# A change to a kernel

A Trainium2 kernel in raw Bass. Each change is traced through the code before it is run; then its result is given, and at the end why.

## The inputs

From the reference program:

~~~python
D_MODEL = 1024
BATCH = 1
SEQ = 512
DEPTH = 1
GRID_W = 64
N_MEM = 256
HEAD_DIM = 64
MIX_WIDTH = D_MODEL
POOL_WIDTH = MIX_WIDTH // 4
POOL_WINDOWS = (2, 4, 8, 16)
POOL_GROUP = POOL_WIDTH // len(POOL_WINDOWS)
MLSTM_WIDTH = MIX_WIDTH // 4
MLSTM_HEADS = MLSTM_WIDTH // HEAD_DIM
MLSTM_CHUNK = 128
MLSTM_CONV = 5
ATTN_Q_WIDTH = MIX_WIDTH // 2
ATTN_Q_HEADS = ATTN_Q_WIDTH // HEAD_DIM
ATTN_KV_HEADS = ATTN_Q_HEADS // 4
ATTN_KV_WIDTH = ATTN_KV_HEADS * HEAD_DIM
Q_BLOCK = 128
ROPE_THETA = 10000.0
IN_SPLITS = (POOL_WIDTH, MLSTM_WIDTH, MLSTM_WIDTH, MLSTM_WIDTH, MLSTM_WIDTH,
             2 * MLSTM_HEADS, 2 * MLSTM_HEADS, ATTN_Q_WIDTH, ATTN_KV_WIDTH, ATTN_KV_WIDTH)
IN_COLS = sum(IN_SPLITS)
CA_HEADS = 4
CA_WIDTH = D_MODEL // 2
CA_HEAD_DIM = CA_WIDTH // CA_HEADS
N_EXPERTS = 16
EC_CAPACITY_FACTOR = 2
D_FF_EXPERT = 2 * D_MODEL
EPS = 1e-6
F32 = jnp.float32
CTX_LEN = 256
MLA_HEADS = 8
MLA_NOPE = 64
MLA_ROPE = 32
MLA_V = 64
Q_LORA = 256
KV_LORA = 128
def setup_inputs(seed=0):
    out = dict(first_inputs(seed))
    for name, value in second_inputs(seed + 1).items():
        if name != "x":
            out[name + "_2"] = value
    return out
def setup_inputs(seed=0):
    import zlib
    import numpy as np
    out = dict(_drawn_inputs(seed))
    spreads = {}
    factors = {'mlstm_norm_g': 3.433,
     'q_norm_g': 8.0,
     'k_norm_g': 8.0,
     'norm_mem_g': 5.406,
     'ctx_2': 5.752,
     'b_mod_2': 8.0,
     'norm_g_2': 8.0,
     'g_cq_2': 8.0,
     'w_uq_2': 5.453,
     'g_ckv_2': 8.0,
     'rpb_2': 55.545}
    for name, (base, spread) in spreads.items():
        noise = np.random.default_rng([zlib.crc32(name.encode()), seed]).standard_normal(out[name].shape)
        drawn = base * np.exp(spread * noise) if base else spread * noise
        out[name] = jnp.asarray(drawn.astype(out[name].dtype))
    for name, factor in factors.items():
        out[name] = (out[name] * factor).astype(out[name].dtype)
    return out
~~~

## The kernel

This version passes the check below. Parts that the changes do not touch are left out, as marked.

~~~python
import math
from contextlib import ExitStack
import numpy as np
import concourse.bass as bass
from concourse import mybir
F32 = mybir.dt.float32
F32R = mybir.dt.float32r
ACT = mybir.ActivationFunctionType
ALU = mybir.AluOpType
AX = mybir.AxisListType.X
P = 128
D = 1024
KD = D // P
S = 512
# ... lines 15 to 28 left out
CA_H, CA_HD = 4, 128
# ... lines 30 to 36 left out
MLA_H, NOPE, ROPE = 8, 64, 32
QK_MLA = NOPE + ROPE
Q_LORA, KV_LORA = 256, 128
NA_H, NA_KR, NA_KC = 8, 8, 16
ROPE_THETA = 10000.0
BANK = 512
NBANK = 8
SLOT = 4096
# ... lines 45 to 83 left out
    def at(self, g):
        return self.psum[:, g % NBANK, :]
    def acquire(self, pe, g):
        if g >= NBANK:
            pe.wait_ge(self.free_sem[g % NBANK], g // NBANK)
    def filled(self, ins, g):
        ins.then_inc(self.full_sem[g % NBANK], 1)
    def full(self, eng, g):
        eng.wait_ge(self.full_sem[g % NBANK], g // NBANK + 1)
    def release(self, ins, g):
        ins.then_inc(self.free_sem[g % NBANK], 1)
    def drained(self, eng, g):
        eng.wait_ge(self.free_sem[g % NBANK], g // NBANK + 1)
def build(nc, a, out):
    ctx = ExitStack()
    pe, act, dve, pool, sp = nc.tensor, nc.scalar, nc.vector, nc.gpsimd, nc.sync
    with ctx:
        sems = {}
        def sem(name):
            if name not in sems:
                sems[name] = ctx.enter_context(nc.semaphore(name))
            return sems[name]
        def sb(name, cols, parts=P):
            return ctx.enter_context(nc.sbuf_tensor(name, [parts, cols], F32))
        psum = ctx.enter_context(nc.psum_tensor("psum", [P, NBANK, BANK], F32))
        B = Banks(nc, ctx, psum)
        ring_at = -(-nc.sbuf_base // 32) * 32
        ring = sb("ring", NSLOT * SLOT)
        x_flat = sb("x_res", T * D)
        hn_flat = sb("hn", T * D)
        W = sb("work_area", 10304)
        x_at = 4 * NSLOT * SLOT + ring_at
        hn_at, W_at = x_at + 4 * T * D, x_at + 8 * T * D
        def rounded(name, o, *dims, base=ring_at):
            return nc.alloc_sbuf_tensor_at(name, [P, *dims], F32R, offset=base + 4 * o)
        const = sb("const_sb", C_COS + NTOK)
        fill = sb("fill", 240)
        small = sb("small", SMALL)
# ... lines 122 to 129 left out
        def cut(base, o, *dims, parts=P):
            n = int(np.prod(dims))
            v = base[0:parts, o:o + n]
            if len(dims) == 2:
                v = v.rearrange("p (a b) -> p a b", a=dims[0])
            if len(dims) == 3:
                v = v.rearrange("p (a b c) -> p a b c", a=dims[0], b=dims[1])
            return v
        def slot(s):
            return ring[:, s * SLOT:(s + 1) * SLOT]
        ident = const[:, C_ID:C_ID + P]
# ... lines 141 to 154 left out
        stat = sm(64)
# ... lines 156 to 167 left out
        def link(ins):
            n_dve[0] += 1
            ins.then_inc(dve_step, 1)
            dve.wait_ge(dve_step, n_dve[0])
# ... lines 172 to 177 left out
        blk_lo = [rounded(f"block_lo{i}", i * SLOT, SLOT) for i in range(2)]
        w_hi = rounded("w_hi", 2 * SLOT, KD, BANK)
        w_in = [cut(slot(i), 0, KD, BANK) for i in (0, 1, 1, 0)]
# ... lines 181 to 183 left out
        ca_wkv = ring[:, 4 * SLOT:6 * SLOT].rearrange("p (k c) -> p k c", k=KD)
        mem = cut(slot(6), 0, 2, D)
        memT = cut(slot(6), 2048, KD, N_MEM)
        kT_ca = cut(W, 0, CA_H, N_MEM)
        v_ca = cut(W, 1024, 2, CA_H * CA_HD)
        hT, hT_lo = cut(slot(7), 0, KD, S), rounded("hT_lo", 7 * SLOT, KD, S)
        hT_hi = rounded("hT_hi", 3 * SLOT, KD, S)
        four = 4 * SLOT
# ... lines 192 to 224 left out
        gate_row = W[:, 9264:9264 + D]
        w_mod = [slot(i)[:, 0:3 * D] for i in (0, 1, 2, 3, 2, 3, 2, 3)]
        mod_sum = [W[:, 2048:2048 + 3 * D], W[:, 5120:5120 + 2 * D]]
        gate_lin = [W[0:1, 7168 + j * BANK:7168 + (j + 1) * BANK] for j in range(2)]
        sq_q = cut(ring, four, T, AT_H, HD)
        w_out = ring[:, 0:2 * SLOT].rearrange("p (k c) -> p k c", k=KD)
        ca_wq = cut(slot(2), 0, KD, CA_H * CA_HD)
        ca_wo = cut(slot(3), 0, CA_H, D)
        rope_t = [cut(W, 9264 + i * 256, AT_H, HD // 2) for i in range(2)]
        p_at = [slot(6)[:, 2048 + i * S:2048 + (i + 1) * S] for i in range(4)]
# ... lines 235 to 241 stand in the diff
        top8 = W[0:N_EXP, 4096:4096 + CAP]
        ctx_n = cut(W, 4160, 2, D)
        hcT = cut(W, 6656, KD, CTX)
        xsT = cut(W, 0, KD, P)
        silu_g = cut(W, 1024, 2, BANK)
        hid = cut(W, 2048, 2, BANK)
# ... lines 248 to 253 left out
        h2T, h2_lo = cut(slot(3), 0, KD, S), rounded("h2_lo", 3 * SLOT, KD, S)
        h2_hi = rounded("h2_hi", 4 * SLOT, KD, S)
        hc_lo = rounded("hc_lo", 5 * SLOT, KD, CTX)
        hc_hi = rounded("hc_hi", 5 * SLOT + 2048, KD, CTX)
        ckv_hi = rounded("ckv_hi", 2 * SLOT + 2048, KD, 160)
        cq_hi = rounded("cq_hi", 2 * SLOT, KD, Q_LORA)
        part_hi = rounded("part_hi", 2 * SLOT, 4, KD, P)
        square_junk, dve_junk = slot(6)[:, 0:D], slot(6)[:, D:2 * D]
        g_row = slot(6)[:, 2048:2048 + D]
        oaT = cut(slot(6), 0, 4, S)
        kT_mla = cut(ring, 6 * SLOT + 2048, MLA_H, NTOK, parts=QK_MLA)
        q_tok = cut(slot(2), 0, T, MLA_H, QK_MLA)
        ckv = cut(hn_flat, 0, KT2, KV_LORA + ROPE)
# ... lines 267 to 278 left out
        kbT = cut(ring, 6 * SLOT + 2048, 4, NTOK)
        vb = cut(ring, 6 * SLOT + 5120, KT2, NA_H * HD)
# ... lines 281 to 283 left out
        woa, woa_lo = cut(ring, 6 * SLOT + 2048, 4, D), rounded("woa_lo", 6 * SLOT + 2048, 4, D)
        wob, wob_lo = cut(slot(3), 0, 4, D), rounded("wob_lo", 3 * SLOT, 4, D)
        wab_hi = [rounded(f"wab_hi{i}", 6144 + i * 1024, 4, 2 * P, base=W_at) for i in range(2)]
        oa_hi, oa_lo = rounded("oa_hi", 0, 4, S, base=hn_at), rounded("oa_lo", 6 * SLOT, 4, S)
        ob_hi, ob_lo = rounded("ob_hi", 7 * SLOT + 2048, 4, S), rounded("ob_lo", 2048, 4, S, base=hn_at)
        yT, yT_lo = cut(W, 2048, KD, S), rounded("yT_lo", 2048, KD, S, base=W_at)
        sgb, yT_hi = cut(slot(5), 0, KD, S), rounded("yT_hi", 5 * SLOT, KD, S)
# ... lines 291 to 295 left out
        g_fin = W[:, D:2 * D]
        na_dram = nc.dram_tensor("na_scratch", [NA_H * (2 * NA_KR - 1), GRID_W, GRID_W], F32, kind="Internal").ap()
        def copy(eng, o, i, scale=None, bias=None):
            if eng is act:
# ... lines 300 to 304 left out
                return act.activation(o, i, ACT.Identity, **kw)
            if scale is None and bias is None:
                return dve.tensor_copy(o, i)
            if scale is None:
                return dve.tensor_scalar(o, i, bias, None, ALU.add)
# ... lines 310 to 315 stand in the diff
            squared, mean_ready, root_ready = sem("rows_squared"), sem("mean_ready"), sem("root_ready")
            norms[0] += 1
            norms[1] += tiles
            turn, rows = norms
            def on_act(junk=None):
# ... lines 321 to 324 left out
                act.activation(rt, ms, ACT.Sqrt).then_inc(root_ready, 1)
# ... lines 326 to 333 left out
        def add_norm(groups, src, dst, mark, arrived=None):
# ... lines 335 to 338 left out
            ss, ms, rt, rs = (stat[:, i * 8:i * 8 + T] for i in range(4))
            def on_act():
                for t in range(T):
# ... lines 342 to 347 left out
                    act.activation(rt[:, t:t + 1], ms[:, t:t + 1], ACT.Sqrt).then_inc(root_ready, 1)
            def on_dve():
                for t in range(T):
                    for n, g in enumerate(groups[2 * t:2 * t + 2]):
                        o = x_sb[:, t, n * BANK:(n + 1) * BANK]
# ... lines 353 to 355 left out
                    dve.tensor_scalar(ms[:, t:t + 1], ss[:, t:t + 1], 1.0 / D, EPS, ALU.mult, ALU.add).then_inc(mean_ready, 1)
# ... lines 357 to 360 left out
        def three_passes(g, o, w, x, weights_move=False):
            pairs = []
            for k in range(w[0].shape[1]):
                (wh, wl), (xh, xl) = ([half[:, k, :] for half in v] for v in (w, x))
                for a_, b_ in ((wh, xh), (wh, xl), (wl, xh)):
                    pairs.append((b_, a_) if weights_move else (a_, b_))
            B.filled(product(g, o, pairs), g)
        def turn_tiles(groups, src, mark, tiles=range(T)):
            for t, half in ((t, half) for t in tiles for half in range(2)):
# ... lines 370 to 372 left out
                for k in range(4):
                    ins = pe.transpose(B.at(g)[:, k * P:(k + 1) * P], src[:, t, (4 * half + k) * P:(4 * half + k + 1) * P], ident)
# ... lines 375 to 388 left out
        def transpose_rows(groups, src, tiles):
            per = BANK // (tiles * P)
            for i, g in enumerate(groups):
                B.acquire(pe, g)
                for k in range(i * per, (i + 1) * per):
                    for t in range(tiles):
                        o = ((k - i * per) * tiles + t) * P
                        ins = pe.transpose(B.at(g)[:, o:o + P], src[:, t, k * P:(k + 1) * P], ident)
                B.filled(ins, g)
        def drain_rows(eng, groups, tiles, dst, scale=None, bias=None):
            per = BANK // (tiles * P)
# ... lines 400 to 424 left out
        def attention(name, heads, segs, q_at, k_at, v_at, dv, pbuf, ptbuf, o_out, ready, bias=None, besides={}):
# ... lines 426 to 431 left out
            tmp_max = lambda i: stat[:, 32 + 2 * (i % 4):34 + 2 * (i % 4)]
            neg_max = lambda i: stat[:, 40 + i % 4:41 + i % 4]
            sums = lambda i: stat[:, 44 + 2 * (i % 4):46 + 2 * (i % 4)]
            recip = lambda i: stat[:, 52 + 2 * (i % 4):54 + 2 * (i % 4)]
            turned = lambda c, j: ptbuf[(c % sets) * len(heads[0]) + j]
            last_out = gid["O", len(heads) - 1][0]
            def on_pe():
                for s, n in ready:
                    pe.wait_ge(s, n)
                for kind, i in order:
# ... lines 442 to 447 left out
                    elif kind == "T":
                        pe.wait_ge(normed, i + 1)
                        for n, g in enumerate(gs):
                            B.acquire(pe, g)
                            for kt in range(4 * n, min(4 * n + 4, nkt)):
                                ins = pe.transpose(B.at(g)[:, (kt % 4) * P:(kt % 4 + 1) * P],
                                                   pbuf[i % np_][:, kt * P:(kt + 1) * P], ident)
# ... lines 455 to 466 left out
            def on_act():
                for kind, i in order:
# ... lines 469 to 485 left out
                    elif kind == "T":
# ... lines 487 to 489 left out
                        for n, g in enumerate(gs):
                            m = min(4, nkt - 4 * n)
                            B.full(act, g)
                            B.release(act.activation(turned(c, j)[:, 4 * n:4 * n + m, qt * P:(qt + 1) * P],
                                                     B.at(g)[:, 0:m * P].rearrange("p (k q) -> p k q", k=m),
                                                     ACT.Identity), g)
# ... lines 496 to 539 left out
        g_columns = B.take(1)
        hn_mix = sem("hn_mix")
        norm1_act, norm1_dve = add_norm([], x_sb, hn, hn_mix, arrived=[sem("x_in0"), sem("x_in1")])
# ... lines 543 to 546 left out
        def first_turns_pe():
            pe.wait_ge(sem("const_in"), 16)
# ... lines 549 to 586 left out
        in_parts = [(0, c * P, P, c * P, None) for c in range(4)]
# ... lines 588 to 590 left out
        in_rounded, in_split = sem("in_rounded"), sem("in_split")
        hT_split = sem("hT_split")
        def round_in_part(i):
            b, c, n, o, used = in_parts[i]
# ... lines 595 to 597 left out
            act.activation(w_hi[:, :, o:o + n], w_in[b][:, :, c:c + n], ACT.Identity).then_inc(in_rounded, 1)
        def rest_of_in_parts(lo, hi):
            for i in range(lo, hi):
                b, c, n, o, _ = in_parts[i]
                pool.wait_ge(in_rounded, i + 1)
                pool.tensor_tensor(w_in_lo[b][:, :, c:c + n], w_in[b][:, :, c:c + n],
                                   w_hi[:, :, o:o + n].bitcast(F32), ALU.subtract).then_inc(in_split, 1)
        def in_part(i):
            b, c, n, o, _ = in_parts[i]
            pe.wait_ge(in_split, i + 1)
# ... lines 608 to 619 left out
        def hT_split_act():
            for g in g_h1:
                B.drained(act, g)
            act.activation(hT_hi[:], hT, ACT.Identity).then_inc(sem("hT_rounded"), 1)
        def hT_split_dve():
            dve.wait_ge(sem("hT_rounded"), 1)
            B.full(dve, g_gate[0])
            dve.tensor_tensor(hT_lo[:], hT, hT_hi[:].bitcast(F32), ALU.subtract).then_inc(hT_split, 1)
# ... lines 628 to 641 left out
        def gate_act():
            g = g_gate[0]
            B.full(act, g)
            B.drained(act, g_columns[0])
            act.activation(gi, B.at(g)[0:8, :], ACT.Identity, bias=gate_bias[:, 0:1])
            B.release(copy(act, gf, B.at(g)[64:72, :], None, gate_bias[:, 1:2]), g)
        def project_act():
# ... lines 649 to 657 left out
            for t, g in enumerate(g_akv):
                B.full(act, g)
                act.activation(ak[:, t], B.at(g)[:, 0:128].rearrange("p (h d) -> p h d", h=2),
                               ACT.Identity).then_inc(sem("ak"), 1)
# ... lines 662 to 678 left out
        def pool_dve():
# ... lines 680 to 689 left out
            for c, lo, hi, s in ((0, 0, 64, p1[0:64, 0, w]), (0, 64, 128, p2[64:128, 0, w]),
                                 (1, 0, 64, p3[0:64, w]), (1, 64, 128, p1[64:128, 1, w])):
                link(dve.tensor_tensor(d_pool[lo:hi, c, :], s, inv_n[lo:hi, c, :], ALU.mult))
                dve.tensor_tensor(d_pool[lo:hi, c, :], d_pool[lo:hi, c, :], upad[lo:hi, c, w],
                                  ALU.subtract).then_inc(sem("pooled"), 1)
# ... lines 695 to 747 left out
        def gate_columns_act():
# ... lines 749 to 751 left out
            act.activation(gcols[:, 0:2], v[:, 0:2], ACT.Identity).then_inc(sem("gate_columns"), 1)
# ... lines 753 to 763 left out
        def silu_c_act():
            B.drained(act, g_columns[0])
# ... lines 766 to 884 left out
        def mlstm_act():
            act.wait_ge(sem("gate_columns"), 1)
            for h in range(ML_H):
                for d, g in enumerate(g_mm[h]):
# ... lines 889 to 894 left out
                    for i in range(T):
                        o = slice(i * P, S) if d == 0 else slice(0, (i + 1) * P)
# ... lines 897 to 901 left out
        def mlstm_values_act(h):
            for d, g in enumerate(g_mo[h]):
                B.full(act, g)
                v = B.at(g)[:, 0:T * V_MOVE].rearrange("p (t e) -> p t e", t=T)
                act.activation((hsum, htmp)[d][:, :, h, :], v[:, :, 0:HD], ACT.Identity).then_inc(sem("ml_values"), 1)
                B.release(act.activation(ml_den[:, 0, d, :, h], v[:, :, HD], ACT.Identity), g)
# ... lines 908 to 910 left out
        def mlstm_pool():
            for h in range(ML_H):
                for d in range(2):
# ... lines 914 to 916 left out
                    pool.affine_select(out=v, in_=v, pattern=[[0, T], [sign, P]], compare_op=ALU.is_ge, fill=0.0,
                                       base=0, channel_multiplier=-sign).then_inc(sem(f"ml_masked{d}"), 1)
        def mlstm_weights_dve(h):
            for d in range(2):
                dve.wait_ge(sem(f"ml_masked{d}"), h + 1)
                for i, g in enumerate(g_ms[h]):
                    o = slice(i * P, S) if d == 0 else slice(0, (i + 1) * P)
# ... lines 924 to 947 left out
        def mlstm_norm_pool():
# ... lines 949 to 959 left out
            rs = stat[:, 16:32].rearrange("p (t h) -> p t h", t=T).unsqueeze(3).to_broadcast([P, T, ML_H, HD])
            pool_link(pool.tensor_tensor(hsum, hsum, rs, ALU.mult))
            pool.tensor_tensor(flat, flat, sig_o, ALU.mult).then_inc(sem("y_mlstm"), 1)
        def mlstm_mean_dve():
            dve.wait_ge(sem("ml_squares"), 1)
            link(dve.tensor_reduce(stat[:, 0:16].rearrange("p (t h) -> p t h", t=T), htmp, AX, ALU.add))
            dve.tensor_scalar(stat[:, 16:32], stat[:, 0:16], 1.0 / HD, EPS, ALU.mult, ALU.add).then_inc(sem("head_means"), 1)
        def mlstm_root_act():
            act.wait_ge(sem("head_means"), 2)
            act.activation(stat[:, 0:16], stat[:, 16:32], ACT.Sqrt).then_inc(sem("head_roots"), 1)
        def mlstm_recip_dve():
            dve.wait_ge(sem("head_roots"), 2)
            dve.reciprocal(stat[:, 16:32], stat[:, 0:16]).then_inc(sem("ml_recip"), 1)
        def mlstm_out_pe():
            pe.wait_ge(sem("y_mlstm"), 1)
            transpose_rows(g_mlT, hsum.rearrange("p t h d -> p t (h d)"), T)
        def mlstm_out_drain(eng):
            drain_rows(eng, g_mlT, T, ymixT[:, 2:4, :])
        def rope_pairs(v, heads):
# ... lines 979 to 982 left out
            for t in range(T):
# ... lines 984 to 987 left out
                link(dve.tensor_tensor(even[:, t], even[:, t], t1, ALU.subtract))
# ... lines 989 to 994 left out
        def heads_dve():
# ... lines 996 to 998 left out
            for v, heads, gn, o, name in head_groups:
                sq = sq_q[:, :, 0:heads, :]
                link(dve.tensor_tensor(sq, v, v, ALU.mult))
                link(dve.tensor_reduce(stat[:, o:o + T * heads].rearrange("p (t h) -> p t h", t=T), sq, AX, ALU.add))
            means = stat[:, 0:N_HEAD_ROWS]
# ... lines 1004 to 1007 left out
            for v, heads, gn, o, name in head_groups:
                rs = stat[:, o:o + T * heads].rearrange("p (t h) -> p t h", t=T).unsqueeze(3).to_broadcast([P, T, heads, HD])
# ... lines 1010 to 1015 left out
        def heads_act():
            act.wait_ge(sem("head_means"), 1)
            means = stat[:, 0:N_HEAD_ROWS]
            act.activation(means, means, ACT.Sqrt).then_inc(sem("head_roots"), 1)
        def heads_pe():
            pe.wait_ge(sem("roped"), 1)
            for i, g in enumerate(g_qT):
                B.acquire(pe, g)
                for t in range(T):
                    ins = pe.transpose(B.at(g)[:, t * P:(t + 1) * P], aq[:, t, 2 * i:2 * i + 2, :].rearrange("p g d -> p (g d)"), ident)
# ... lines 1026 to 1029 left out
            for t in range(T):
                ins = pe.transpose(B.at(g)[:, t * P:(t + 1) * P], ak[:, t].rearrange("p h d -> p (h d)"), ident)
# ... lines 1032 to 1039 left out
        half = lambda h: slice((h // 4) * HD, (h // 4 + 1) * HD)
        attn_pe, attn_act, attn_dve, g_attn_end = attention(
# ... lines 1042 to 1046 left out
        g_mlT = B.take(2)
        g_out1 = B.take(2 * T)
        def add_product_pe(groups, lhs, rhs, chunks):
            for i, g in enumerate(groups):
                t, n = i // 2, i % 2
                B.acquire(pe, g)
                B.filled(product(g, B.at(g), [(lhs(k)[:, t * P:(t + 1) * P], rhs(k)[:, n * BANK:(n + 1) * BANK])
                                              for k in range(chunks)]), g)
        def out1_pe():
            pe.wait_ge(sem("w_out_in"), 16 * 3)
            for g in (*g_pool, *g_mlT, g_attn_end):
                B.drained(pe, g)
            add_product_pe(g_out1, lambda k: ymixT[:, k, :], lambda k: w_out[:, k, :], KD)
        hn_mem = sem("hn_mem")
        norm2_act, norm2_dve = add_norm(g_out1, x_sb, hn_ca, hn_mem)
        g_gate_row = B.take(2)
        g_mod = B.take(1)
        g_h2 = B.take(KD)
        g_modT = B.take(1)
        g_qca = B.take(CA_H)
        def qca_pe():
            pe.wait_ge(sem("ca_wq_in"), 16)
            for g in g_h2:
                B.drained(pe, g)
            for h, g in enumerate(g_qca):
                B.acquire(pe, g)
                B.filled(product(g, B.at(g), [(ca_wq[:, k, h * CA_HD:(h + 1) * CA_HD], hT[:, k, :]) for k in range(KD)]), g)
# ... lines 1074 to 1092 stand in the diff
        g_logitT = B.take(1)
        g_h3 += B.take(2)
        hn_ctx = sem("hn_ctx")
        normc_act, normc_dve = rms_rows(ctx_n, ctx_n, 2, D, hn_ctx)
        hT_junk = cut(W, 6656, 2, D)
# ... lines 1098 to 1102 left out
        def route_pe():
# ... lines 1104 to 1118 left out
            for t in range(T):
                ins = pe.transpose(B.at(g)[:, t * N_EXP:(t + 1) * N_EXP], logitsT[:, t * P:(t + 1) * P], ident[0:N_EXP, 0:N_EXP])
# ... lines 1121 to 1124 left out
            for t in range(T):
                ins = pe.transpose(B.at(g)[0:N_EXP, t * P:(t + 1) * P], aff[:, t, :], ident)
# ... lines 1127 to 1131 left out
            for t in range(T):
                ins = pe.transpose(B.at(g)[:, t * N_EXP:(t + 1) * N_EXP], slotT[:, t * P:(t + 1) * P], ident[0:N_EXP, 0:N_EXP])
# ... lines 1134 to 1149 left out
        def route_dve():
# ... lines 1151 to 1157 left out
            link(dve.tensor_reduce(stat[:, 32:36], v, AX, ALU.max))
            B.release(dve.tensor_tensor(aff, v, stat[:, 32:36].unsqueeze(2).to_broadcast([P, T, N_EXP]), ALU.subtract), g)
            dve.wait_ge(sem("exp_logits"), 1)
            link(dve.tensor_reduce(stat[:, 36:40], aff, AX, ALU.add))
            link(dve.reciprocal(stat[:, 40:44], stat[:, 36:40]))
            dve.tensor_tensor(aff, aff, stat[:, 40:44].unsqueeze(2).to_broadcast([P, T, N_EXP]), ALU.mult).then_inc(sem("aff"), 1)
# ... lines 1164 to 1176 left out
            B.release(dve.tensor_scalar(slot_of, B.at(g)[:, 0:T * N_EXP].rearrange("p (t e) -> p t e", t=T), 1.0, None,
                                        ALU.subtract), g)
# ... lines 1179 to 1192 left out
            q = i - KD
            return w_down[bass.ds(expert, 1), q * 512:(q + 1) * 512, :].rearrange("e (j p) d -> p (e j) d", p=P)
        def piece_target(s, i):
            return slot(s) if i < KD else slot(s).rearrange("p (j d) -> p j d", j=4)
# ... lines 1197 to 1203 stand in the diff
                    sp.dma_start(ctx_n, a["ctx_2"][0].rearrange("(t p) d -> p t d", p=P)).then_inc(sem("ctx_in"), 16)
                for i in slots:
                    load_piece(0, i, i)
            with sp.Fori(0, PAIRS - 1) as p:
                for n in range(AHEAD, PIECES + AHEAD):
# ... lines 1209 to 1222 left out
        def experts_pe():
            for g in before_experts:
                B.drained(pe, g)
            with pe.Fori(0, PAIRS) as p:
# ... lines 1227 to 1234 left out
                for t in range(T):
                    ins = pe.transpose(psum[:, 7, t * P:(t + 1) * P], selg[:, t, :], ident)
# ... lines 1237 to 1239 left out
                for e in range(2):
                    for k in range(KD):
                        w = piece(12 * e + k, p)
                        for c in range(4):
                            for h in range(2):
                                ins = pe.matmul(psum[h * 64:(h + 1) * 64, c, :], xsT[:, k, e * CAP:(e + 1) * CAP],
                                                w[:, (2 * c + h) * BANK:(2 * c + h + 1) * BANK],
                                                start=(k == 0), stop=(k == KD - 1), skip_group_check=True)
                        ins.then_inc(slot_free[(12 * e + k) % NSLOT], 1)
                    for b in range(2):
                        pe.wait_ge(hid_ready, 4 * p + 2 * e + b + 1)
                        for j in range(4):
                            ins = pe.transpose(psum[:, TURN[b], j * P:(j + 1) * P], hid[:, b, j * P:(j + 1) * P], ident)
                        ins.then_inc(hidT_full, 1)
                    for q in range(4):
# ... lines 1255 to 1260 left out
                        for j in range(4):
                            for n in range(2):
                                ins = pe.matmul(psum[n * 64:(n + 1) * 64, 6, :], hidT[b][:, j, h, :],
                                                w[:, j, n * BANK:(n + 1) * BANK], start=(q == 0 and j == 0),
# ... lines 1265 to 1268 left out
                for i, bank in enumerate(ADD_BANKS):
                    t, n = i // 2, i % 2
                    pe.matmul(psum[:, bank, :], selgT[:, t * P:(t + 1) * P], ypair[:, n * BANK:(n + 1) * BANK],
# ... lines 1272 to 1279 left out
        def experts_act():
            with act.Fori(0, PAIRS) as p:
                act.wait_ge(xsT_full, 2 * p + 1)
                v = psum[:, GATHER[0], :].rearrange("p (k c) -> p k c", k=4)
                for k in range(4):
                    ins = act.activation(xsT[:, k, :], v[:, k, :], ACT.Identity, scale=gain["norm_ffn_g"][:, k:k + 1])
                ins.then_inc(xsT_sb[0], 1)
                for e in range(2):
# ... lines 1288 to 1291 left out
                    act.activation(hidT[0].rearrange("p j h c -> p (j h c)"), psum[:, TURN[0], :],
                                   ACT.Identity).then_inc(hidT_sb[0], 1)
                    y_done(act, p, e)
                    for n in range(2):
                        act.activation(ypair[e * 64:(e + 1) * 64, n * BANK:(n + 1) * BANK], psum[n * 64:(n + 1) * 64, 6, :],
                                       ACT.Identity).then_inc(y_sb, 1)
        def experts_dve():
            link(dve.memset(stat[:, 0:1], 0.0))
            dve.memset(stat[:, 1:2], 0.0).then_inc(added, 1)
            iota = const[:, C_IOTA:C_IOTA + CAP]
            with dve.Fori(0, PAIRS) as p:
# ... lines 1303 to 1305 left out
                for t in range(T):
                    for e in range(2):
                        o = slice(e * CAP, (e + 1) * CAP)
# ... lines 1309 to 1325 left out
                for i, bank in enumerate(ADD_BANKS):
                    t, n = i // 2, i % 2
                    o = x_sb[:, t, n * BANK:(n + 1) * BANK]
# ... lines 1329 to 1331 left out
        blocks = [(w2, C2["ckv"], 160), (w2, C2["cq"], Q_LORA), (w2, C2["za"], BANK)]
        blocks += [(w2, C2[n], BANK) for n in ("kb", "qb", "zb", "vb")]
        blocks += [(w2, C2[n] + j * BANK, BANK) for j in range(2) for n in ("ga", "gb")]
        BLOCK = dict(ckv=0, cq=1, za=2, kb=3, qb=4, zb=5, vb=6, g=7)
# ... lines 1336 to 1344 left out
        parts = [(BLOCK["ckv"], 0, 160, ckv_hi), (BLOCK["cq"], 0, Q_LORA, cq_hi)]
# ... lines 1346 to 1348 left out
        PART = dict(ckv=0, cq=1, za=2, kb=6, qb=10, zb=14, vb=18, g=22)
        w_rounded, w_split = sem("w_rounded"), sem("w_split")
        def round_part(i, used=None):
            b, c, n, high = parts[i]
            act.wait_ge(block_loaded[b % 2], 16 * (b // 2 + 1))
            if used is not None:
                B.full(act, used)
            act.activation(high[:], block_view(b)[:, :, c:c + n], ACT.Identity).then_inc(w_rounded, 1)
        def rest_of_parts(lo, hi):
            for i in range(lo, hi):
                b, c, n, high = parts[i]
                pool.wait_ge(w_rounded, i + 1)
                pool.tensor_tensor(block_lo(b)[:, :, c:c + n], block_view(b)[:, :, c:c + n],
                                   high[:].bitcast(F32), ALU.subtract).then_inc(w_split, 1)
# ... lines 1363 to 1369 left out
                src, c0, n = blocks[b]
                if b >= 2:
                    B.full(sp, last_of_block[b - 2])
                sp.dma_start(block_view(b), src[:, c0:c0 + n].rearrange("(k p) c -> p k c", p=P)).then_inc(block_loaded[b % 2], 16)
        hn_x2 = sem("hn_x2")
# ... lines 1375 to 1380 stand in the diff
                else:
                    act.wait_ge(sem("xg"), t + 1)
# ... lines 1383 to 1392 stand in the diff
                pool.wait_ge(added, 2 * T * (PAIRS - 1) + 2 * t + 3)
                pool.tensor_tensor(hn[:, t, :], x_sb[:, t, :], g_row, ALU.mult).then_inc(sem("xg"), 1)
        def two_norms_dve():
            dve.wait_ge(sem("g_row_in"), 16)
            dve.wait_ge(added, 2 * T * PAIRS + 1)
# ... lines 1398 to 1402 left out
            link(dve.tensor_scalar(means2[:, 0:T], sums2[:, 0:T], 1.0 / D, EPS, ALU.mult, ALU.add))
            link(dve.reciprocal(recips2[:, 0:T], means2[:, 0:T]))
            link(dve.tensor_tensor(means2[:, T:], sums2[:, T:], recips2[:, 0:T], ALU.mult))
            dve.tensor_scalar(means2[:, T:], means2[:, T:], 1.0 / D, EPS, ALU.mult, ALU.add).then_inc(sem("x_means"), 1)
# ... lines 1407 to 1418 left out
        def ctx_split(eng):
            if eng is act:
                act.activation(hc_hi[:], hcT, ACT.Identity).then_inc(sem("hc_rounded"), 1)
            else:
                eng.wait_ge(sem("hc_rounded"), 1)
                eng.tensor_tensor(hc_lo[:], hcT, hc_hi[:].bitcast(F32), ALU.subtract).then_inc(sem("hc_split"), 1)
        def x2_split(eng):
            tile = lambda v, t: v[:, :, t * P:(t + 1) * P]
            for t in range(T + 1):
                if t < T:
                    drain_tiles(eng, g_x2[2 * t:2 * t + 2], tile(h2T, t), mod[:, KD:, 0], mod[:, 0:KD, 0])
                    if eng is act:
                        for g in g_x2[2 * t:2 * t + 2]:
                            B.drained(act, g)
                        act.activation(tile(h2_hi, t), tile(h2T, t), ACT.Identity).then_inc(h2_rounded, 1)
                        if t == 1:
                            round_part(PART["cq"])
                if eng is dve and t >= 1:
                    dve.wait_ge(h2_rounded, t)
                    dve.tensor_tensor(tile(h2_lo, t - 1), tile(h2T, t - 1), tile(h2_hi, t - 1).bitcast(F32),
                                      ALU.subtract).then_inc(h2_split, 1)
# ... lines 1440 to 1446 left out
        last_of_block.update({BLOCK["ckv"]: g_ckv[-1], BLOCK["cq"]: g_cq[-1], BLOCK["za"]: g_za[-1]})
        def mla_in_pe():
            for i, (name, groups, n) in enumerate((("ckv", g_ckv, 160), ("cq", g_cq, Q_LORA))):
                w = part(PART[name])
                for t, g in enumerate(groups):
                    pe.wait_ge(*((h2_split, t + 1) if t < T else (sem("hc_split"), 1)))
                    B.acquire(pe, g)
                    three_passes(g, B.at(g)[:, 0:n], w, tokens(t), weights_move=True)
            channels_pe("za", g_za)
        def channels_pe(name, groups):
            for c, g in enumerate(groups):
                w = part(PART[name] + c)
                B.acquire(pe, g)
                three_passes(g, B.at(g), w, h2)
        norm_kv_act, norm_kv_dve = rms_rows(ckv[:, :, 0:KV_LORA], ckv[:, :, 0:KV_LORA], KT2, KV_LORA, sem("ckv_n"))
        norm_q_act, norm_q_dve = rms_rows(cq, cq, T, Q_LORA, sem("cq_n"))
        def mla_in_act():
            for t, g in enumerate(g_ckv):
                B.full(act, g)
                B.release(copy(act, ckv[:, t, :], B.at(g)[:, 0:160]), g)
            for c in range(2):
                round_part(PART["za"] + c, g_ckv[-1])
# ... lines 1469 to 1474 left out
            for c in range(2, 4):
                round_part(PART["za"] + c, g_cq[-1])
# ... lines 1477 to 1482 left out
        def rotate_halves(v, cos, sin, done=None):
# ... lines 1484 to 1490 left out
            link(dve.tensor_tensor(x1, x1, t1, ALU.subtract))
            return dve.tensor_tensor(x2, x2, t0, ALU.add)
        cos2, sin2 = (const[:, c:c + 64].rearrange("p (t a f) -> p t a f", t=T, a=2) for c in (C_COS2, C_SIN2))
        def mla_in_dve():
            norm_kv_dve()
            kr = ckv[:, 0:T, KV_LORA:].rearrange("p t (a x f) -> p t a x f", a=2, x=2)
# ... lines 1497 to 1506 left out
        def mla_up_pe():
            pe.wait_ge(sem("ckv_n"), KT2)
            pe.wait_ge(sem("kr"), 1)
            for groups, c0, n in ((g_ckvT, 0, KV_LORA), (g_krT, KV_LORA, ROPE)):
                for i, g in enumerate(groups):
                    B.acquire(pe, g)
                    for t in range(T * i, min(T * i + T, KT2)):
                        ins = pe.transpose(B.at(g)[0:n, (t % T) * P:(t % T + 1) * P], ckv[:, t, c0:c0 + n], ident)
                    B.filled(ins, g)
            pe.wait_ge(sem("cq_n"), T)
            for c, g in enumerate(g_cqT):
                B.acquire(pe, g)
                for t in range(T):
                    ins = pe.transpose(B.at(g)[:, t * P:(t + 1) * P], cq[:, t, c * P:(c + 1) * P], ident)
# ... lines 1521 to 1538 left out
            for h, g in enumerate(g_qT2):
                B.acquire(pe, g)
                for t in range(T):
                    ins = pe.transpose(B.at(g)[0:QK_MLA, t * P:(t + 1) * P], q_tok[:, t, h, :], ident)
# ... lines 1543 to 1654 left out
        def wab_part(i, w, w_lo, landed, groups, name):
# ... lines 1656 to 1658 left out
            used = groups[2 * i - 3] if i >= 2 else (g_ya[2 * i + 5] if name == "b" else g_na_end)
# ... lines 1660 to 1676 left out
        def round_out_part(i):
            whole, high, low, landed, used = out_parts[i]
# ... lines 1679 to 1682 left out
            act.activation(high, whole, ACT.Identity).then_inc(out_rounded, 1)
        def rest_of_out_parts(lo, hi):
            for i in range(lo, hi):
                whole, high, low, landed, used = out_parts[i]
                pool.wait_ge(out_rounded, i + 1)
                pool.tensor_tensor(low, whole, high.bitcast(F32), ALU.subtract).then_inc(out_split, 1)
# ... lines 1689 to 1712 left out
        def round_y(j):
            act.wait_ge(sem("yT"), j + 1)
            act.activation(yT_hi[:, j, :], yT[:, j, :], ACT.Identity).then_inc(sem("yT_rounded"), 1)
# ... lines 1716 to 1739 left out
        def y_dve():
# ... lines 1741 to 1754 left out
            for i, g in enumerate(g_out3):
                t, n = i // 2, i % 2
                c = slice(n * BANK, (n + 1) * BANK)
# ... lines 1758 to 1765 left out
        def rest_of_y(j):
            dve.wait_ge(sem("yT_rounded"), j + 1)
            dve.tensor_tensor(yT_lo[:, j, :], yT[:, j, :], yT_hi[:, j, :].bitcast(F32), ALU.subtract).then_inc(sem("yT_split"), 1)
        last_stat = stat[:, 0:2 * T].rearrange("p (t i) -> p t i", i=2)
        last_turn = list(norms)
        squared, mean_ready, root_ready = sem("rows_squared"), sem("mean_ready"), sem("root_ready")
        def last_norm_act():
            for t in range(T):
# ... lines 1774 to 1776 left out
                act.activation(last_stat[:, t, 0:1], last_stat[:, t, 1:2], ACT.Sqrt).then_inc(root_ready, 1)
        def last_norm_dve(t):
# ... lines 1779 to 1781 left out
            dve.tensor_scalar(last_stat[:, t, 1:2], last_stat[:, t, 0:1], 1.0 / D, EPS, ALU.mult, ALU.add).then_inc(mean_ready, 1)
# ... lines 1783 to 1790 left out
        def first_loads():
            sp.dma_start(const[:, 0:C_END], a["shape_const"]).then_inc(sem("const_in"), 16)
            sp.dma_start(mem, a["mem"][0].rearrange("(t p) d -> p t d", p=P)).then_inc(sem("mem_in"), 16)
            for i in range(2):
                t = slice(2 * i, 2 * i + 2)
# ... lines 1796 to 1827 left out
            for j in range(2):
                sp.dma_start(gate_lin[j], a["b_mod_2"][:, 2 * D + j * BANK:2 * D + (j + 1) * BANK]).then_inc(sem("gate_lin_in"), 16)
# ... lines 1830 to 1841 left out
            sp.dma_start(ca_wo, a["ca_wo"][0].rearrange("(k p) c -> p k c", p=P)).then_inc(sem("ca_wo_in"), 16)
# ... lines 1843 to 1864 left out
        def second_loads():
# ... lines 1866 to 1869 left out
            sp.dma_start(g_row, row_of(a["final_norm_g"], D)).then_inc(sem("g_row_in"), 16)
# ... lines 1871 to 1884 left out
            sp.dma_start(g_fin, row_of(a["final_g_2"], D)).then_inc(sem("g_fin_in"), 16)
# ... lines 1886 to 1902 left out
        def _(_):
# ... lines 1904 to 1913 left out
            for v in range(2):
                ins = pool.memset(pick[:, v, v:v + 1], 1.0)
            ins.then_inc(sem("pads"), 1)
            rest_of_in_parts(4, len(in_parts))
            mlstm_pool()
# ... lines 1919 to 1924 stand in the diff
            ctx_split(pool)
            rest_of_parts(1, PART["g"] + 8)
            rest_of_out_parts(0, 1)
            rest_of_parts(PART["g"] + 8, PART["g"] + 12)
            rest_of_out_parts(1, 2)
            rest_of_parts(PART["g"] + 12, len(parts))
            rest_of_out_parts(2, len(out_parts))
        @block.tensor
        def _(_):
# ... lines 1934 to 1948 left out
            turn_tiles(g_h2, hn_ca, hn_mem)
# ... lines 1950 to 1958 left out
            mla_pe()
            na_in_pe()
            na_ready_pe()
            na_pe()
            y_pe()
# ... lines 1964 to 1971 stand in the diff
                round_in_part(i)
            gate_act()
            memory_drain(act)
            gates_act()
            project_act()
# ... lines 1977 to 1979 left out
            heads_act()
            project_vo_act()
            pool_act()
            mlstm_act()
# ... lines 1984 to 1989 stand in the diff
            qca_drain(act)
            ca_act()
            norm3_act()
            drain_tiles(act, g_h3, hT, gain["norm_ffn_g"])
# ... lines 1994 to 2008 left out
        def _(_):
            drain_rows(dve, g_memT, 2, memT)
            norm1_dve()
            B.drained(dve, g_columns[0])
# ... lines 2013 to 2026 left out
            drain_tiles(dve, g_h2, hT, gain["norm_mem_g"])
# ... lines 2028 to 2045 left out
_INPUTS = ["x", "mem", "norm_mix_g", "w_in", "pool_w", "pool_scale", "mlstm_conv_w", "mlstm_gate_b", "mlstm_norm_g",
           "q_norm_g", "k_norm_g", "w_out", "norm_mem_g", "ca_wq", "ca_wkv", "ca_wo", "norm_ffn_g", "router_w",
           "expert_w_gu", "expert_w_down", "final_norm_g", "c_2", "ctx_2", "c_ctx_2", "w_mod_2", "b_mod_2", "norm_g_2",
           "w_in_2", "g_cq_2", "w_uq_2", "g_ckv_2", "w_ukv_2", "rpb_2", "w_oa_2", "w_ob_2", "w_out_2", "final_g_2"]
def kernel(**inputs):
# ... lines 2051 to 2056 left out
    out = nc.dram_tensor("out", (1, S, D), F32, kind="ExternalOutput").ap()
    build(nc, aps, out)
    return run_bass_kernel_spmd(nc, [arrays], core_ids=[0]).results[0]["out"]
~~~

## The check

Each version is built for the chip and then run in the instruction-level simulator with its race detector on. The run must end, and the outputs must be finite and agree with the reference within bounds. A version can fail by a data race, a semaphore race, a deadlock, NaN or inf, wrong values, a read of memory that it has not written, or a refusal by the build. The simulator fills memory that was never written with NaN and refuses most reads of bytes that still belong to an earlier tile.

## Change 1, to the kernel above

~~~diff
--- before.py
+++ after.py
@@ -235,7 +235,8 @@
         pt_at = [cut(slot(7), i * 2048, T, S) for i in range(2)]
         hn_ca = cut(ring, four, T, D)
         qT_ca = cut(W, 2048, CA_H, S)
-        oT_ca = cut(W, 4096, CA_H, S)
+        ca_wo_lo, ca_wo_hi = rounded("ca_wo_lo", 3 * SLOT, CA_H, D), rounded("ca_wo_hi", 6 * SLOT, CA_H, D)
+        oT_hi, oT_lo = rounded("oT_hi", 4096, CA_H, S, base=W_at), rounded("oT_lo", 5 * SLOT, CA_H, S)
         p_ca = [W[:, 6144 + i * N_MEM:6144 + (i + 1) * N_MEM] for i in range(4)]
         pt_ca = [cut(W, 7168, 2, S), cut(W, 8192, 2, S)]
         affT, left, slotT, ones16 = (W[0:N_EXP, 2048 + i * S:2048 + (i + 1) * S] for i in range(4))
@@ -310,6 +311,9 @@
             if bias is None:
                 return dve.tensor_scalar(o, i, scale, None, ALU.mult)
             return dve.tensor_scalar(o, i, scale, bias, ALU.mult, ALU.add)
+        def load_sqrt_act():
+            act.wait_ge(sem("const_in"), 16)
+            act.activation(stat[:, 62:63], ident[:, 0:1], ACT.Sqrt)
         norms = [0, 0]
         def rms_rows(src, dst, tiles, width, mark):
             ss, ms, rt, rs = (stat[:, i * 8:i * 8 + tiles] for i in range(4))
@@ -1074,19 +1078,34 @@
         def qca_drain(eng):
             for h, g in enumerate(g_qca):
                 drain(eng, g, qT_ca[:, h, :], B.at(g), CA_HD ** -0.5)
+        def split_o(i, o):
+            link(dve.tensor_copy(oT_hi[:, i, :], o))
+            return dve.tensor_tensor(oT_lo[:, i, :], o, oT_hi[:, i, :].bitcast(F32), ALU.subtract)
+        def ca_wo_act():
+            act.wait_ge(sem("ca_wo_in"), 16)
+            B.full(act, g_attn_end)
+            B.full(act, g_mlT[-1])
+            act.activation(ca_wo_hi[:], ca_wo, ACT.Identity).then_inc(in_rounded, 1)
+        def ca_wo_pool():
+            pool.wait_ge(in_rounded, len(in_parts) + 1)
+            pool.tensor_tensor(ca_wo_lo[:], ca_wo, ca_wo_hi[:].bitcast(F32), ALU.subtract).then_inc(in_split, 1)
         ca_pe, ca_act, ca_dve, g_ca_end = attention(
             "ca", [(h,) for h in range(CA_H)], [N_MEM],
             lambda h, qt: qT_ca[:, h, qt * P:(qt + 1) * P], lambda h, si: kT_ca[:, h, :],
             lambda h, kt: v_ca[:, kt, h * CA_HD:(h + 1) * CA_HD], CA_HD, p_ca, pt_ca,
-            lambda i, o: dve.tensor_copy(oT_ca[:, i, :], o), [])
+            lambda i, o: split_o(i, o), [])
         g_out2 = B.take(2 * T)
         def ca_all_pe():
             for g in g_qca:
                 B.drained(pe, g)
             ca_pe()
-            pe.wait_ge(sem("ca_wo_in"), 16)
+            pe.wait_ge(in_split, len(in_parts) + 1)
             B.drained(pe, g_ca_end)
-            add_product_pe(g_out2, lambda k: oT_ca[:, k, :], lambda k: ca_wo[:, k, :], CA_H)
+            for i, g in enumerate(g_out2):
+                t, c = slice(i // 2 * P, (i // 2 + 1) * P), slice(i % 2 * BANK, (i % 2 + 1) * BANK)
+                B.acquire(pe, g)
+                three_passes(g, B.at(g), [v[:, :, c] for v in (ca_wo_hi, ca_wo_lo)], [v[:, :, t] for v in (oT_hi, oT_lo)],
+                             weights_move=True)
         hn_ffn = sem("hn_ffn")
         norm3_act, norm3_dve = add_norm(g_out2, x_sb, hn, hn_ffn)
         g_h3 = [*B.take(KD - 2)]
@@ -1197,7 +1216,7 @@
         def load_piece(expert, i, s):
             sp.dma_start(piece_target(s, i), piece_source(expert, i)).then_inc(slot_loaded[s], 16)
         def experts_sp():
-            for used, slots in ((g_out1[-1], (0, 1, 6)), (g_h2[-1], (4,)), (g_qca[-1], (5, 2)), (g_out2[-1], (3,)),
+            for used, slots in ((g_out1[-1], (0, 1)), (g_h2[-1], (4,)), (g_qca[-1], (2,)), (g_out2[-1], (3, 5, 6)),
                                 (g_logit[0], (7,))):
                 B.full(sp, used)
                 if 3 in slots:
@@ -1375,6 +1394,7 @@
         g_x2 = B.take(2 * T)
         sums2, means2, roots2, recips2 = (stat[:, 32 + 8 * i:40 + 8 * i] for i in range(4))
         def two_norms_act():
+            load_sqrt_act()
             for n, (i, t) in enumerate(((0, 0), (0, 1), (0, 2), (1, 0), (1, 1), (0, 3), (1, 2))):
                 if i == 0:
                     act.wait_ge(added, 2 * T * (PAIRS - 1) + 2 * t + 3)
@@ -1383,10 +1403,9 @@
                 act.activation(square_junk, (x_sb, hn)[i][:, t, :], ACT.Square,
                                accum_out=sums2[:, i * T + t:i * T + t + 1]).then_inc(sem("x_squared"), 1)
                 act.wait_ge(sem("x_squared"), n + 1)
-            round_part(PART["ckv"])
-            act.activation(square_junk[:, 0:1], square_junk[:, 0:1], ACT.Sqrt)
             act.wait_ge(sem("x_means"), 1)
             act.activation(roots2, means2, ACT.Sqrt).then_inc(sem("x_roots"), 1)
+            round_part(PART["ckv"])
         def two_norms_pool():
             pool.wait_ge(sem("g_row_in"), 16)
             for t in range(T - 1):
@@ -1919,6 +1938,7 @@
             mod_pool(0, 2)
             mlstm_norm_pool()
             mod_pool(2, 3)
+            ca_wo_pool()
             na_table_build()
             two_norms_pool()
             rest_of_parts(0, 1)
@@ -1964,8 +1984,9 @@
         @block.scalar
         def _(_):
             drain_rows(act, g_memT, 2, memT)
+            load_sqrt_act()
+            norm1_act()
             columns_act()
-            norm1_act()
             drain_tiles(act, g_h1, hT, gain["norm_mix_g"])
             hT_split_act()
             for i in range(4):
@@ -1984,6 +2005,7 @@
             heads_drain(act)
             attn_act()
             mlstm_out_drain(act)
+            ca_wo_act()
             norm2_act()
             mod_act()
             drain_tiles(act, g_h2, hT, gain["norm_mem_g"])
~~~

### Trace

1. Hunks in order.
 - `oT_ca` becomes `oT_hi` (W 4096..6144) and `oT_lo` (slot 5, first half). `ca_wo_hi` takes slot 6, and `ca_wo_lo` lies over `ca_wo` in slot 3.
 - `load_sqrt_act` waits `const_in`, reads `ident` column 0 and writes `stat` column 62.
 - `split_o`, `ca_wo_act` and `ca_wo_pool` add one increment each to `in_rounded` and `in_split`. `ca_all_pe` uses `three_passes`.
 - `experts_sp` moves slots 5 and 6 to the wait on `g_out2[-1]`.
 - `two_norms_act` loads Sqrt first and rounds `ckv` last.
 - Pool gains `ca_wo_pool`. The scalar block gains `load_sqrt_act` and `ca_wo_act`, and swaps `norm1_act` with `columns_act`.

2. Sizes. `rounded("oT_hi", 4096, CA_H, S, base=W_at)` has 4*512 = 2048 columns: W 4096..6144, the old range of `oT_ca`. `p_ca` starts at 6144 and `qT_ca` ends at 4096, so the neighbours are clear. `oT_lo` covers slot 5 columns 0..2048. `ca_wo_hi` has 4*1024 = 4096 columns, exactly slot 6. These are placed views over reserved memory and cost no new space.

3. `split_o`: does the second instruction read `oT_hi` before the first has landed? The Trainium skill, on VectorE, warns that a same-engine read-after-write is not made safe by the drain. `link` puts `then_inc(dve_step, 1)` on the copy and waits for the new count, so the read follows completion. The subtraction has one PSUM input, `o`, and one SBUF input, which is legal. Both outputs are 128 by 512 in SBUF. It returns the subtraction, in the place where the old callback returned its copy.

4. Does PE see all four heads? Heads i = 0, 1, 2, 3 are written by DVE in turn, and `B.drained(pe, g_ca_end)` stays in `ca_all_pe`. The last callback's returned instruction is now the low half for head 3. It sits behind every earlier copy and subtraction on a FIFO engine, each copy being also waited on. The lines of `attention` that attach the release are left out, but the callback keeps the same return contract.

5. Slot 5: who still uses it when head 0's `oT_lo` is written? The old kernel let SP overwrite slot 5 once `g_qca[-1]` was full. `ca_all_pe` waits for every `g_qca` to drain before `ca_pe`, and DVE's first O output follows PE's products there. The write therefore comes after the point at which the slot was already free. The next tenant is an expert piece, now behind `B.full(sp, g_out2[-1])`, after the last product's read.

6. Slot 6 is taken earlier than before: the old load waited for `g_out1[-1]`, while `ca_wo_act` waits for `g_attn_end` and `g_mlT[-1]` to fill. Is a reader cut off? The printed tenants are `mem`, `memT` and `p_at` at 2048..4096. `mem` and `memT` feed the early key and value work that `p_at` already replaces in part. `p_at` is read by the T transposes, and the last O product needs those transposes, so `g_attn_end` full closes it. `ymixT`, which `out1_pe` reads later, needs 8*512 = 4096 columns, a whole slot, and cannot share slot 6 with live `p_at`. `g_mlT[-1]` covers the transposes of `hsum`, wherever that lies. Some views are left out; the printed ones are covered.

7. Rounded weights. With N = `len(in_parts)`, ACT's new increment makes `in_rounded` N+1. Pool waits N+1, subtracts, and makes `in_split` N+1; PE waits N+1. `rest_of_in_parts(4, len(in_parts))` is earlier on Pool. Can another increment satisfy N+1? Each part accounts for one per semaphore, one engine raises each, and earlier waits stop at N. The in-place write of `ca_wo_lo` happens after ACT's completed read of `ca_wo`, and each Pool lane reads and writes the same element. GpSimd touches only SBUF here.

8. Could `act.wait_ge(sem("ca_wo_in"), 16)` block ahead of `norm2_act`? It would if the load of `ca_wo` waited on something from `norm2_act` or `mod_act`. Slot 3 carries `w_mod` chunks first, so its load follows their consumers. On Pool, `mod_pool(0, 2)`, `mlstm_norm_pool` and `mod_pool(2, 3)` precede `ca_wo_pool`; the SP waits before line 1841 and the `mod_pool` body are left out. The printed lines show no edge from `mod_act` to that load. This stays the main uncertainty.

9. `three_passes(g, B.at(g), [v[:, :, c] ...], [v[:, :, t] ...], weights_move=True)`: `w[0].shape[1]` is 4. For i = 0, t is 0..128 and c is 0..512; for i = 3, 128..256 and 512..1024; for i = 7, 384..512 and 512..1024. Stationary is 128 by 128 and moving is 128 by 512, 12 products in one 2 KiB bank. `weights_move` makes the activation half stationary, matching the old `lhs`. Acquire and filled remain once each.

10. Slot 3: SP reloads it after `g_out2[-1]` is full, when both weight halves have been read. `ctx_n` at W 4160 overlaps `oT_hi`, but its DMA sits behind the same `3 in slots` wait. Slot 2 keeps the wait on `g_qca[-1]`; slots 0 and 1 keep `g_out1[-1]`. SP's awaited groups run forward in PE order.

11. `stat[:, 62:63]`: does another access meet it? Attention's `recip` ends at 60, the norms use 0..32, routing stops at 44. `recips2` spans 56..64, and its upper half may be written later. DVE reaches it through `x_roots`, raised by an ACT instruction behind the dummy write in a strict FIFO, which orders the pair. `ident` is covered by `const_in` at 16.

12. The swap: `norm1_act` needs x and DVE's means, and `norm1_dve` precedes `B.drained(dve, g_columns[0])`, so DVE does not wait on columns first. A later PE group needing the columns bank waits only until `columns_act`, which does not sit behind any h1 drain. `drain_tiles(act, g_h1, ..., gain[...])` still follows `columns_act`.

13. In `two_norms_act`, moving `round_part(PART["ckv"])` past `x_means` makes Pool's `rest_of_parts(0, 1)` later. DVE's means depend on squares and `xg`, both earlier than that Pool call, so no loop forms. The removed dummy Sqrt carried no semaphore.

14. Weighing: no fault has been followed to a failure. The riskiest new access is ACT's write of `ca_wo_hi` over slot 6, closed by `B.full(act, g_attn_end)` and `B.full(act, g_mlT[-1])`; the unseen ordering of the `ca_wo` load leaves some chance of a hang. The forecast is that the version runs to the end with values in bounds.

Verdict before the run: it passes the check (chance of passing: 75 in 100).

### Result

The version failed with a data race.

~~~text
RaceCondition: Single-core race (core 0)
READ(small) without proper synchronization with prior op WRITE(small) which is Activation instruction #14, but this READ is only synchronized with Activation instructions through #12.
Prior Instruction I-6220 : ACT Activation wait:S[bank_full4]>=1 out=[dt.float32@small_set:[[672, 128], [1, 89]]] in=[dt.float32@psum_set+2048:[[4096, 128], [1, 89]], 0, 1, 0] func=ActivationFunctionType.Identity 
Current Instruction I-6223 : ACT Activation wait:S[bank_full5]>=1 out=[dt.float32@ring_set+28672:[[32768, 128], [1, 128]]] in=[dt.float32@psum_set+2560:[[4096, 128], [1, 128]], 0, dt.float32@small_set:[[672, 128], [1, 1]], 0] func=ActivationFunctionType.Identity 
~~~

## Trying a fix

I-6220 reads 89 columns of PSUM at 2048, bank 4, and writes `small`; it is likely the copy in `columns_act`, whose body is left out. I-6223 reads bank 5 at 2560, writes ring column 28672 = 7 * 4096, the start of `hT`, and takes a [128, 1] operand from `small`. That is the drain with `gain["norm_mix_g"]`. ACT has synchronized with itself only through #12, and the write is #14. The swap put `norm1_act`, whose waits likely covered the write, before `columns_act`; step 12 checked order alone. The reader needs the completion of the writer. `B.drained(act, g_columns[0])` supplies it before the drain, as `gate_act`, `silu_c_act` and the DVE block already wait, and keeps the swap. No other printed reader shows the same slip.

~~~diff
--- before.py
+++ after.py
@@ -1988,4 +1988,5 @@
             norm1_act()
             columns_act()
+            B.drained(act, g_columns[0])
             drain_tiles(act, g_h1, hT, gain["norm_mix_g"])
             hT_split_act()
~~~

The wait holds the first `hT` drain until the bank of the columns is released, likely by `columns_act`. It adds no increment and no space, and `gate_act` already waits for the same count later on ACT, so a hang is unlikely. The remaining risk is a fault that this one hid, above all the early write of `ca_wo_hi` over slot 6 or the left-out order of the `ca_wo` load. A pass is likely. Chance of passing: 85 in 100.

The patched version passed the check.

The pass confirms that the missing wait between the column copy and the drain was the fault reported, and shows no second one behind it; the patched version was not run on a chip. The wait cures the fault and keeps the swap. That `columns_act` makes the copy and its bank's release, and that waits in `norm1_act` covered it before, were guesses at left-out lines.

## Why change 1 failed

A value that one ACT instruction writes and a later one takes as its scale needs a wait or an explicit drain that covers the writer's completion. The Trainium skill's VectorE page gives the chip's side: a ScalarE accumulator output used as the next op's `scale` with no semaphore between was read stale in every trial on trn2. The column copy writes an ordinary output, but the hazard is of the same kind. Waits inside `norm1_act` likely protected these lines before.

The trace in hindsight. Step 12 went wrong. It says "`drain_tiles(act, g_h1, ..., gain[...])` still follows `columns_act`" and closes there, taking ACT queue order as completion order. Step 3 had applied the right rule to `split_o`, asking for a wait between producer and consumer on one engine, and step 12 did not carry it over to ACT.

The printed code showed the need: `gate_act` calls `B.drained(act, g_columns[0])` before using `gate_bias`, `silu_c_act` opens with the same line, and the DVE block has `B.drained(dve, g_columns[0])` after `norm1_dve()`. The printed lines of the swap put no such wait before `drain_tiles`. Step 14 then named the write of `ca_wo_hi` as the riskiest access, while the race lay in the swap that step 12 had closed.

Step 1 also misstates the hunk: `split_o` raises neither `in_rounded` nor `in_split`; `ca_wo_act` raises the first and `ca_wo_pool` the second, as step 7 has it. This had no part in the failure.

Step 11 leans on a "strict FIFO" as well, but together with a wait. There DVE waits on a later ACT instruction's increment; the patched version keeps that code and passed, so it was no failure in the check.

To carry over. When a reorder changes what stands between an instruction that writes a value and a later instruction on the same engine that reads it, look for a wait or an explicit drain between them that covers the writer's completion; queue order on the engine does not make the read safe.
